# A change to a kernel

A Trainium2 kernel in raw Bass. Each change is traced through the code before it is run; then its result is given, and at the end why.

## The inputs

From the reference program:

~~~python
D_MODEL = 1024
BATCH = 1
SEQ = 256
DEPTH = 2
EPS = 1e-6
ROPE_THETA = 10000.0
D_FF = 2816
CONV_K = 4
BLOCK = 128
D_MIX = 2 * D_MODEL
SSD_WIDTH = D_MIX // 2
SSD_HEAD_DIM = 64
SSD_HEADS = SSD_WIDTH // SSD_HEAD_DIM
SSD_GROUPS = 2
SSD_STATE = 128
SSD_CONV_DIM = SSD_WIDTH + 2 * SSD_GROUPS * SSD_STATE
SSD_CHUNK = 128
ML_WIDTH = D_MIX - SSD_WIDTH
ML_HEADS = 4
ML_V_DIM = ML_WIDTH // ML_HEADS
ML_QK_DIM = ML_V_DIM // 2
ML_CHUNK = 128
HY_SPLITS = (SSD_WIDTH, SSD_CONV_DIM, SSD_HEADS, ML_HEADS * ML_QK_DIM, ML_HEADS * ML_QK_DIM,
             ML_WIDTH, ML_WIDTH, ML_HEADS, ML_HEADS)
HY_IN = sum(HY_SPLITS)
ATT_HEAD_DIM = 64
ATT_HEADS = D_MODEL // ATT_HEAD_DIM
IDX_HEADS = ATT_HEADS // 2
IDX_DIM = ATT_HEAD_DIM
TOPK_MAX = 256
SA_SPLITS = (ATT_HEADS * ATT_HEAD_DIM, ATT_HEAD_DIM, ATT_HEAD_DIM, IDX_HEADS * IDX_DIM, IDX_DIM, IDX_HEADS)
SA_IN = sum(SA_SPLITS)
N_EVEN = (DEPTH + 1) // 2
N_ODD = DEPTH // 2
GRID_W = 64
NA_HEADS = 8
NA_HEAD_DIM = 64
def setup_inputs(seed=0):
    out = dict(first_inputs(seed))
    for name, value in second_inputs(seed + 1).items():
        if name != "x":
            out[name + "_2"] = value
    return out
def setup_inputs(seed=0):
    import zlib
    import numpy as np
    out = dict(_drawn_inputs(seed))
    spreads = {}
    factors = {'hy_conv_b': 2.89,
     'hy_d_skip': 3.611,
     'hy_igate_bias': 64.0,
     'hy_mlstm_norm': 3.438,
     'sa_q_norm': 8.0,
     'sa_k_norm': 8.0,
     'na_q_norm_2': 8.0,
     'na_k_norm_2': 8.0,
     'na_rpb_2': 5.971,
     'gla_gf_up_2': 2.669,
     'gla_gf_bias_2': 22.546,
     'gla_gb_bias_2': 43.04,
     'gla_out_norm_2': 3.886,
     'mla_cq_norm_2': 8.0,
     'mla_ckv_norm_2': 8.0,
     'mla_q_norm_2': 8.0,
     'mla_k_norm_2': 8.0,
     'ffn2_norm_2': 2.696,
     'gla_gb_up_2': 8.0}
    for name, (base, spread) in spreads.items():
        noise = np.random.default_rng([zlib.crc32(name.encode()), seed]).standard_normal(out[name].shape)
        drawn = base * np.exp(spread * noise) if base else spread * noise
        out[name] = __import__('jax').numpy.asarray(drawn.astype(out[name].dtype))
    for name, factor in factors.items():
        out[name] = (out[name] * factor).astype(out[name].dtype)
    return out
~~~

## The kernel

This version passes the check below. Parts that the changes do not touch are left out, as marked.

~~~python
from contextlib import ExitStack
import concourse.bass as bass
import numpy as np
from concourse import mybir
F32 = mybir.dt.float32
F32R = mybir.dt.float32r
BF16 = mybir.dt.bfloat16
I32 = mybir.dt.int32
ALU = mybir.AluOpType
ACT = mybir.ActivationFunctionType
AX = mybir.AxisListType
P = 128
S = 256
TT = S // P
D = 1024
KD = D // P
# ... lines 17 to 21 left out
SLOTS = 4
# ... lines 23 to 25 left out
COLS = 256
# ... lines 27 to 34 left out
ML_H = 4
# ... lines 36 to 46 left out
SA_H, SA_IH, SA_D = 16, 8, 64
SA_IN = SA_H * SA_D + 2 * SA_D + SA_IH * SA_D + SA_D + SA_IH
SA_K, SA_V, SA_QI = 1024, 1088, 1152
SA_KI, SA_WI = SA_QI + SA_IH * SA_D, SA_QI + SA_IH * SA_D + SA_D
SA_TILES = (4, 5, 6, 0, 1, 2, 3)
SA_W = [min(COLS, SA_IN - i * COLS) for i in SA_TILES]
SA_ROW = P + S
# ... lines 54 to 68 left out
G_CW, G_CB, G_SSD, G_ML, G_GLA, G_CQ, G_CKV = 96, 144, 156, 164, 172, 174, 178
# ... lines 70 to 75 left out
C_ID, C_CAUS_T, C_INV = 0, 128, 256
# ... lines 77 to 117 left out
        self.next, self.uses, self.filled = 0, [0] * 4, [0] * 4
    def take(self, by_piece=False):
        b = self.next
        self.next = (b + 1) % 4
        self.uses[b] += 1
        self.filled[b] += not by_piece
        return b
class Thread:
    def __init__(self, e, step):
        self.e, self.step = e, step
        self.see, self.banks, self.piece = Tally(), Banks(), 0
    def link(self, ins):
        ins.then_inc(self.step, 1)
        self.e.wait_ge(self.step, self.see(self.step))
# ... lines 132 to 134 left out
def two_blocks(nc, A, out):
    with ExitStack() as ctx:
        def sb(name, shape, dt=F32, where=ctx):
            return where.enter_context(nc.sbuf_tensor(name, shape, dt))
        def sem(name):
            return ctx.enter_context(nc.semaphore(name))
        xT = sb("xT", [P, KD, S])
        hT = sb("hT", [P, 2, KD, S], F32R)
# ... lines 143 to 146 left out
        parts = (part_hi, part_lo)
# ... lines 148 to 154 left out
        gated_room = ctx.enter_context(nc.sbuf_tensor("gated_room", [P, 2048], F32))
# ... lines 156 to 165 left out
        squares = sb("squares", [P, 2048])
        sums = silu_gate[:, 0, 0:S]
        one_col = sb("one_col", [P, 1])
        root_col = sb("root_col", [P, TT])
# ... lines 170 to 173 left out
        stat = sb("stat", [P, 4, 32])
# ... lines 175 to 178 left out
        bank = ctx.enter_context(nc.psum_tensor("bank", [P, 4, 512], F32))
# ... lines 180 to 186 left out
        ctx.enter_context(nc.sbuf_tensor("later_room", [P, TT * SSD_W + ML_H * S], F32))
# ... lines 188 to 219 left out
        with ExitStack() as m:
# ... lines 221 to 224 left out
            with ExitStack() as g:
                sa = sb("sa", [P, TT, SA_IN], where=g)
                sa_kd = sb("sa_kd", [P, TT, 2, P], where=g)
# ... lines 228 to 237 left out
                sa_prob = sb("sa_prob", [P, 3, SA_ROW], where=g)
                sa_pT = sb("sa_pT", [P, 2, SA_ROW], where=g)
                sa_m = sb("sa_m", [P, 2, 2, TT], where=g)
# ... lines 241 to 279 left out
        taken = [sem(f"bank_taken{i}") for i in range(4)]
        piece_done = sem("piece_done")
        first_in, small_in, later_in, gains_in = sem("first_in"), sem("small_in"), sem("later_in"), sem("gains_in")
        x_in = [sem(f"x_in{i}") for i in range(2)]
        sa_score, sa_max, sa_exp, sa_norm = sem("sa_score_full"), sem("sa_max_ready"), sem("sa_exp_ready"), sem("sa_norm_ready")
        sa_flip, sa_flipped, sa_value = sem("sa_flip_full"), sem("sa_flipped"), sem("sa_value_full")
        sa_out_hi, sa_out_lo = sem("sa_out_hi"), sem("sa_out_lo")
        sa_mask, sa_diag_made, sa_summed = sem("sa_mask_ready"), sem("sa_diag_made"), sem("sa_index_summed")
# ... lines 288 to 317 left out
        norm_src, squares_ready = sem("norm_src"), sem("squares_ready")
        flip_src = sem("flip_src")
# ... lines 320 to 324 left out
        ident = const[:, C_ID:C_ID + P]
# ... lines 326 to 332 left out
        def halves(b, w=COLS):
            return bank[:, b, :].rearrange("p (a c) -> p a c", a=2)[:, :, 0:w]
# ... lines 335 to 340 left out
        def all_taken(t):
            for b in range(4):
                if t.banks.uses[b]:
                    t.e.wait_ge(taken[b], t.banks.uses[b])
        def claim(t, by_piece=False):
# ... lines 346 to 353 left out
        def load(t, src, i=None):
# ... lines 355 to 375 left out
        def split_lo(t, n, i=None):
            if n < len(PIECES):
                size = PIECES[n]
                t.e.wait_ge(hi_ready, later(n + 1, i, LOOP))
                t.e.tensor_tensor(part_lo[:, n % SLOTS, 0:size], raw[:, n % SLOTS, 0:size],
                                  part_hi[:, n % SLOTS, 0:size].bitcast(F32), ALU.subtract).then_inc(lo_ready, 1)
        def next_hi(t):
            t.piece += 1
            split_hi(t, t.piece - 1 + LEAD)
        def next_lo(t):
            t.piece += 1
            split_lo(t, t.piece - 1 + LEAD)
        def through(t):
            return SLOTS + t.piece
        def arrived(t, i=None, n=None):
            if n is None:
                n = t.piece
                t.piece += 1
            t.e.wait_ge(lo_ready, later(n + 1, i, LOOP))
            return n % SLOTS
        def slot_cols(s, part, w=COLS):
            return parts[part][:, s, 0:KD * w].rearrange("p (k c) -> p k c", k=KD)
        def slot_rows(s, part, n=D):
            return parts[part][:, s, 0:2 * n].rearrange("p (k c) -> p k c", k=2)
        PASSES = ((0, 0), (0, 1), (1, 0))
        def ffn_sync(t, wg, wu, wd):
# ... lines 402 to 405 left out
            n0 = t.piece
# ... lines 407 to 421 left out
        def ffn_up(t, c, s, which, between=None):
# ... lines 423 to 456 left out
        def down_tile(pe, rows_hl, moving, d, first, last):
            for g, w in PASSES:
                mm = pe.matmul(acc[:, d // 2, (d % 2) * S:(d % 2 + 1) * S], rows_hl(w)[:, d * P:(d + 1) * P], moving(g),
                               start=(first and d % 2 == 0 and g + w == 0), stop=(last and g == 1),
                               skip_group_check=True)
            return mm
        def ffn_down(pe, c, s, first=False, last=False):
# ... lines 464 to 470 left out
        def ffn_tensor(t, k):
# ... lines 472 to 478 left out
            n0 = t.piece
# ... lines 480 to 493 left out
            n0 = n0 + 6
# ... lines 495 to 507 left out
        def ffn_scalar(t, k):
            act = t.e
            n0 = t.piece
# ... lines 511 to 533 left out
        def ffn_vector(t, k):
            dve = t.e
            n0 = t.piece
# ... lines 537 to 579 left out
        def hT_waits(t):
            n, m = t.see(hT_ready, KD) - KD, t.see(hT_hi, KD) - KD
            return lambda k: t.e.wait_ge(hT_hi, m + k + 1), lambda k: t.e.wait_ge(hT_ready, n + k + 1)
# ... lines 583 to 596 left out
        def pre_scalar(t, at):
# ... lines 598 to 603 left out
            act.activation(squares[:, :], xT[:, :, :].rearrange("p k s -> p (k s)"), ACT.Square).then_inc(x_squares, 1)
            if t.piece:
                next_hi(t)
        def root_row_scalar(t):
            act = t.e
            act.wait_ge(root_row_full, t.see(root_row_full))
            act.activation(root_row[:, :], acc[:, 1, 0:S], ACT.Copy).then_inc(root_row_ready, 1)
            act.wait_ge(root_row_ready, t.see(root_row_ready))
        def acc_filled(t, b, all_told=False):
            if b < 3 or all_told:
                t.e.wait_ge(acc_full, t.see(acc_full))
            else:
                t.e.wait_ge(piece_done, SLOTS + t.piece + 2)
        def add_vector(t, b, scale):
# ... lines 618 to 626 left out
            dve.sem_inc(acc_taken, 1)
            t.see(acc_taken)
        def pre_vector(t, at, scale):
# ... lines 630 to 632 left out
            def low(b):
                dve.wait_ge(hT_hi, t.see(hT_hi, 2))
                for k in (2 * b, 2 * b + 1):
                    dve.scalar_tensor_tensor(hT[:, 1, k, :], xT[:, k, :], gain[:, at + k:at + k + 1],
                                             hT[:, 0, k, :].bitcast(F32), ALU.mult, ALU.subtract).then_inc(hT_ready, 1)
# ... lines 638 to 645 left out
        def sums_vector(t):
# ... lines 647 to 650 left out
            dve.tensor_tensor(sums[:, :], squares[:, 0:S], squares[:, S:2 * S], ALU.add).then_inc(sums_ready, 1)
        def root_col_vector(t):
# ... lines 653 to 656 left out
            dve.tensor_tensor(root_col[:, :], y, w, ALU.mult).then_inc(root_col_ready, 1)
        def rms_scalar(t, src, n, d):
            act = t.e
            act.wait_ge(norm_src, t.see(norm_src))
# ... lines 661 to 665 left out
            act.activation(sq, src, ACT.Square).then_inc(squares_ready, 1)
            t.see(squares_ready)
        def root_vector(t, total, d, last_factor=False):
            dve = t.e
            o, n = total.offset % 32, total.shape[-1]
            v, y, w = (stat[:, j, o:o + n] for j in (1, 2, 3))
            t.link(dve.tensor_scalar(v, total, 1.0 / d, EPS, ALU.mult, ALU.add))
            t.link(dve.tensor_scalar(y.bitcast(I32), v.bitcast(I32), -0.5, float(0x5f3759df), ALU.mult, ALU.add))
            def weight():
                if n == 1:
                    t.link(dve.scalar_tensor_tensor(w, y, y, v, ALU.mult, ALU.mult))
                else:
                    t.link(dve.tensor_tensor(w, y, y, ALU.mult))
                    t.link(dve.tensor_tensor(w, w, v, ALU.mult))
            weight()
            t.link(dve.scalar_tensor_tensor(total, w, 0.375, w, ALU.mult, ALU.mult))
            t.link(dve.scalar_tensor_tensor(total, w, -1.25, total, ALU.mult, ALU.add))
            t.link(dve.scalar_tensor_tensor(y, total, 1.875, y, ALU.add, ALU.mult))
            weight()
            t.link(dve.tensor_scalar(w, w, -0.5, 1.5, ALU.mult, ALU.add))
            if last_factor:
                return y, w
            t.link(dve.tensor_tensor(y, y, w, ALU.mult))
            return y
        def squares_wanted(t):
            t.e.sem_inc(norm_src, 1)
            t.see(norm_src)
        def mean_root_vector(t, n, d, behind_sum=None, wanted=False):
# ... lines 694 to 696 left out
            dve.wait_ge(squares_ready, t.see(squares_ready))
            t.link(dve.tensor_reduce(stat[:, 0, 0:n], squares[:, 0:n * d].rearrange("p (n d) -> p n d", n=n), AX.X,
                                     ALU.add))
            y = root_vector(t, stat[:, 0, 0:n], d)
# ... lines 701 to 703 left out
        def rms_vector(t, src, n, d, behind_sum=None, wanted=False):
            dve = t.e
            y = mean_root_vector(t, n, d, behind_sum, wanted)
            if len(src.shape) == 3:
                yb = y.unsqueeze(2).to_broadcast([P, n, d])
            else:
# ... lines 710 to 724 stand in the diff
                    t.banks.take()
                    continue
                b = filled(t)
                ks = range(k0, min(k0 + 2, n))
                if not callable(scale):
                    parts = [(dst[0:rows_out, k0:k0 + len(ks), :],
                              bank[0:rows_out, b, 0:len(ks) * S].rearrange("p (k s) -> p k s", s=S), scale)]
                else:
                    parts = [(dst[0:rows_out, k, :], bank[0:rows_out, b, (k - k0) * S:(k - k0 + 1) * S], scale(k))
                             for k in ks]
                for o, i, g in parts:
                    if mine == 0:
                        ins = t.e.activation(o, i, ACT.Copy, scale=1.0 if g is None else g)
# ... lines 738 to 740 left out
        def flip_scalar(t, dst, n, scale=None, rows_out=P):
            flip_out(t, dst, n, scale, rows_out, 0)
        def flip_alone_scalar(t, dst, n):
            for k0 in range(0, n, 2):
                m = min(2, n - k0)
                b = filled(t)
                t.e.activation(dst[:, k0:k0 + m, :], bank[:, b, 0:m * S].rearrange("p (k s) -> p k s", s=S), ACT.Copy)\
                    .then_inc(taken[b], 1)
        def flip_alone_vector(t, n):
            t.e.sem_inc(flip_src, 1)
            for k0 in range(0, n, 2):
                t.banks.take()
        def flip_vector(t, dst, n, scale=None, rows_out=P):
            t.e.sem_inc(flip_src, 1)
# ... lines 755 to 757 left out
        def split_flip_scalar(t, dst, n, scale=None):
# ... lines 759 to 766 left out
        def split_flip_vector(t, dst, n, scale=None, signal=True):
            if signal:
                t.e.sem_inc(flip_src, 1)
# ... lines 770 to 780 left out
        def project_tensor(t, widths, feature_major=False, h_waits=None, root=False):
            pe = t.e
            for i, w in enumerate(widths):
                s = arrived(t)
                b = claim(t, by_piece=True)
                for a in range(2):
                    def product(k, p, q, first, last):
                        if feature_major:
                            return pe.matmul(bank[:, b, a * S:(a + 1) * S], slot_cols(s, q)[:, k, a * P:(a + 1) * P],
                                             hT[:, p, k, :], start=first, stop=last)
                        return pe.matmul(bank[:, b, a * COLS:a * COLS + w], hT[:, p, k, a * P:(a + 1) * P],
                                         slot_cols(s, q, w)[:, k, :], start=first, stop=last)
                    if h_waits and a == 0:
                        for ks, low in ((range(0, 6), False), (range(0, 4), True), (range(6, KD), False), (range(4, KD), True)):
                            for k in ks:
                                h_waits[low](k)
                                if low:
                                    mm = product(k, 1, 0, False, k == KD - 1)
                                else:
                                    product(k, 0, 0, k == 0, False)
                                    product(k, 0, 1, False, False)
                    else:
                        for k in range(KD):
                            for p, q in PASSES:
                                mm = product(k, p, q, k == 0 and p + q == 0, k == KD - 1 and p == 1)
                    if root and i == 1 and a == 0:
                        root_col_tensor(t)
                mm.then_inc(piece_done, 1)
                if root and i == 1:
                    root_row_tensor(t)
                h_waits = None
        def project_scalar(t, dsts, func=ACT.Copy):
            for dst in dsts:
                b = t.banks.take(by_piece=True)
                next_hi(t)
                t.e.wait_ge(piece_done, through(t))
                for a in range(TT):
                    ins = t.e.activation(dst[:, a, :], halves(b, dst.shape[-1])[:, a, :], func,
                                         scale=root_col[:, a:a + 1])
                ins.then_inc(taken[b], 1)
        def project_vector(t, n):
            for _ in range(n):
                t.banks.take(by_piece=True)
                next_lo(t)
# ... lines 825 to 828 left out
        def project_rows_vector(t, dsts, scale=1.0):
            dve = t.e
            for dst in dsts:
                b = t.banks.take(by_piece=True)
                next_lo(t)
                dve.wait_ge(piece_done, through(t))
                dve.scalar_tensor_tensor(dst, halves(b), scale, root_rows(2), ALU.mult, ALU.mult).then_inc(taken[b], 1)
                dve.wait_ge(taken[b], t.banks.uses[b])
# ... lines 837 to 878 left out
        def out_piece(t, actT, k0, first=False, last=False):
# ... lines 880 to 888 left out
        def hybrid_tensor(t):
# ... lines 890 to 1047 left out
            def flip(src, made, ks=range(0, 8, 2)):
                written = []
# ... lines 1050 to 1073 left out
        def hybrid_scalar(t):
            act = t.e
            silu_of = lambda lo, hi: act.activation(conv[:, lo:hi, :], conv[:, lo:hi, :], ACT.Silu)
            def taps(i):
                act.wait_ge(hy_rows_in, i + 1)
                for k in (2 * XBC_TILES[i], 2 * XBC_TILES[i] + 1):
                    ins = act.activation(conv[:, k, :], xbc[:, k, 0:S], ACT.Identity,
                                         bias=gain[:, G_CB + k:G_CB + k + 1], scale=gain[:, G_CW + k:G_CW + k + 1])
# ... lines 1082 to 1126 left out
            def decays(dst, bias, h, slot_free=None):
# ... lines 1128 to 1130 left out
                for j in range(2):
                    for c in range(TT):
                        o = j * S + c * P
                        ins = act.activation(dst[:, o:o + P], bank[:, b, o:o + P], ACT.Exp,
                                             bias=bias[:, c, h + j:h + j + 1])
# ... lines 1136 to 1166 left out
            def values(c, heads):
                for h in heads:
# ... lines 1169 to 1173 left out
                    act.activation(junk[:, h, :], bank[:, b, 0:ML_V], ACT.Square,
                                   accum_out=stat[:, 0, 8 + c * ML_H + h:9 + c * ML_H + h]).then_inc(taken[b], 1)
            def squares_of(g):
                act.wait_ge(hy_gated, g + 1)
                for a in range(TT):
                    ins = act.activation(zg[:, a, g * 512:(g + 1) * 512], xs[:, a, g * 512:(g + 1) * 512], ACT.Square,
                                         accum_out=stat[:, 0, 2 * a + g:2 * a + g + 1])
                ins.then_inc(hy_squares, 1)
# ... lines 1182 to 1205 left out
        def hybrid_vector(t):
# ... lines 1207 to 1230 left out
            first = []
# ... lines 1232 to 1264 left out
            for c in range(TT):
                cc = slice(c * P, (c + 1) * P)
                last = c * P + P - 1
# ... lines 1268 to 1301 left out
            def take():
                b = t.banks.take()
                return evicted(b)
# ... lines 1305 to 1315 left out
            dve.tensor_tensor(xde.rearrange("p (h d) -> p h d", h=SSD_H), xd[:, 0, :].rearrange("p (h d) -> p h d", h=SSD_H),
                              cols[:, 0, 32:48].unsqueeze(2).to_broadcast([P, SSD_H, 64]), ALU.mult).then_inc(hy_xde, 1)
# ... lines 1318 to 1369 left out
            dve.tensor_tensor(kw[:, :, :], bank_of(b).rearrange("p (h n) -> p h n", h=ML_H),
                              cols[:, 0, 56:60].unsqueeze(2).to_broadcast([P, ML_H, P]), ALU.mult).then_inc(taken[b], 1)
# ... lines 1372 to 1396 left out
            dve.sem_inc(hy_roots, 1)
# ... lines 1398 to 1414 left out
            y = root_vector(t, total, ML_V)
            t.link(dve.tensor_tensor(hden[:, 1, :], hden[:, 1, :], y, ALU.mult))
            o_banks.append(evicted(t.banks.take(by_piece=True)))
            next_lo(t)
# ... lines 1419 to 1427 left out
            next_lo(t)
            split_flip_vector(t, hT, 8, gain_col(G_ML), signal=False)
            for _ in range(5):
                next_lo(t)
        def sparse_sync(t):
            for i, w in zip(SA_TILES, SA_W):
                load_cols(t, A["sa_w_in"][0], i * COLS, w)
            for r in range(0, 8, 2):
                load_rows(t, A["sa_w_out"][0], r)
# ... lines 1437 to 1443 stand in the diff
                for a, o, n in SA_PARTS:
                    mm = pe.matmul(bank[:, b, o:o + n], sa_qiT[r:r + 64, h // 2, a * P:(a + 1) * P],
                                   sa_kiT[r:r + 64, 0, 0:n], start=True, stop=True)
                mm.then_inc(full[b], 1)
                made.append((taken[b], t.banks.uses[b]))
            return made
        def out_rows_tensor(t, k0):
            pe = t.e
            s = arrived(t)
            for d in range(KD):
# ... lines 1454 to 1470 stand in the diff
            pe.wait_ge(sa_diag_made, 1)
            for h in range(SA_IH):
                pe.wait_ge(*made[h])
                for a, o, n in SA_PARTS:
# ... lines 1475 to 1485 stand in the diff
                    if i > 1:
# ... lines 1487 to 1493 stand in the diff
                        mm = pe.matmul(bank[:, b, o:o + n], sa_qT[lo(i):lo(i) + 64, i // 2, a * P:(a + 1) * P],
                                       sa_kT[lo(i):lo(i) + 64, 0, 0:n], start=False, stop=True, skip_group_check=True)
                    mm.then_inc(sa_score, 1)
                if i == SA_H // 2 - 1:
                    pe.wait_ge(flip_src, t.see(flip_src))
                    for k in range(4):
                        for a in range(TT):
                            o = (k % 2) * S + a * P
                            mm = pe.transpose(acc[:, k // 2, o:o + P], sa[:, a, (k + 4) * P:(k + 5) * P], ident)
                    mm.then_inc(sa_late_full, 1)
                if i in OUT_STEPS:
                    if i == OUT_STEPS[0]:
                        acc_is_free(t)
                    pe.wait_ge(sa_out_lo, i - 4)
                    out_rows_tensor(t, 2 * OUT_STEPS.index(i))
                h = i - 2
                if 0 <= h < SA_H:
                    pe.wait_ge(sa_norm, h + 1)
# ... lines 1512 to 1531 stand in the diff
                return lambda part: dst[r:r + 64, part, h // 2, :], r, 64
            return at
        def head_views(ap, at, heads, d=64):
            v = ap[:, :, at:at + heads * d].rearrange("p a (h d) -> p a h d", d=d)
            return v
        def index_scalar(t, h0):
            for h in range(h0, h0 + 4):
                b = filled(t)
                t.e.activation(sa_index[:, h, :], bank[:, b, 0:SA_ROW], ACT.Relu,
                               scale=float(SA_IH) ** -0.5 * float(SA_D) ** -0.5).then_inc(taken[b], 1)
        def flip_scaled_scalar(t, dst, n, scale=1.0):
            for k0 in range(0, n, 2):
                m = min(2, n - k0)
# ... lines 1545 to 1611 stand in the diff
            n0 = t.piece
# ... lines 1613 to 1623 stand in the diff
                dve.tensor_tensor(v[:, :, :, 0:32], tmp[0], tmp[1], ALU.subtract)
                t.link(dve.tensor_tensor(v[:, :, :, 32:64], tmp[2], tmp[3], ALU.add))
            plain = (cos, sin, sin, cos)
            gained = [sa_rope[:, n, :, :] for n in range(4)]
            root_col_vector(t)
            dve.wait_ge(later_in, later_loaded(0))
            t.see(root_row_ready)
            dve.tensor_copy(sa_ident[:, :], ident)
            g_lo, g_hi = (rows[:, R_SAQ + n:R_SAQ + n + 32].unsqueeze(1).to_broadcast([P, TT, 32]) for n in (0, 32))
# ... lines 1633 to 1639 stand in the diff
            for n in range(2):
# ... lines 1641 to 1659 stand in the diff
            joined(v, 1)
# ... lines 1661 to 1679 stand in the diff
            t.link(ins)
            for _ in range(TOPK // 8):
                for a, o, n in SA_PARTS:
                    ins = dve.max(sa_m8[:, a, :], sa_sc[:, o:o + n])
                t.link(ins)
# ... lines 1685 to 1687 left out
            t.link(dve.tensor_scalar(sa_sc[:, :], sa_sc[:, :], 0.5 * TAKEN_KEY, NEG, ALU.is_gt, ALU.mult))
            for a, o, n in SA_PARTS:
                ins = dve.tensor_tensor(sa_bias[:, o:o + n], sa_sc[:, o:o + n], late(C_CAUS + a * S, n), ALU.add)
            ins.then_inc(sa_mask, 1)
            for i in range(SA_H + 3):
# ... lines 1693 to 1701 stand in the diff
                    t.link(dve.reciprocal(sa_r[:, h % 2, :], sa_m[:, h % 2, 1, :]))
                    for a, o, n in SA_PARTS:
# ... lines 1704 to 1729 stand in the diff
            def load_z(tiles):
                for i in tiles:
                    load_cols(t, A["w_in_2"][l], i * COLS, min(COLS, Z_IN - i * COLS))
            def load_gates(n):
# ... lines 1734 to 1754 left out
        def flip_banks(t, src, n, rows_out=P, order=None):
# ... lines 1756 to 1765 left out
        def gate_scalar(t, n):
# ... lines 1767 to 1771 left out
            act.wait_ge(piece_done, through(t))
# ... lines 1773 to 1776 left out
        def branch_tensor(t, k0):
# ... lines 1778 to 1790 left out
            mm.then_inc(piece_done, 1)
        def branch_halves_tensor(t, k0):
# ... lines 1793 to 1805 left out
            mm.then_inc(piece_done, 1)
        def combine(t, n):
            dve = t.e
            for a in range(TT):
                if a == 0:
                    dve.wait_ge(acc_full, t.see(acc_full))
                else:
                    dve.wait_ge(piece_done, through(t))
# ... lines 1814 to 1817 left out
            dve.sem_inc(acc_taken, 4)
            t.see(acc_taken, 4)
            dve.sem_inc(gt_free, 1)
        def combine_half(t, n):
# ... lines 1822 to 1824 left out
            else:
                dve.wait_ge(piece_done, through(t))
# ... lines 1827 to 1834 left out
            dve.sem_inc(acc_taken, 2)
            t.see(acc_taken, 2)
        def na_tensor(t, l):
            pe = t.e
            base = NA_H * l
            lo = lambda h: 64 * (h % 2)
# ... lines 1841 to 1896 left out
        def na_scalar(t, l):
# ... lines 1898 to 1919 left out
            def exponential(i):
                act.wait_ge(na_max, base + i + 1)
                for a in range(TT):
                    ins = act.activation(soft[:, i % 3, a, :], soft[:, i % 3, a, :], ACT.Exp,
                                         bias=soft_m[:, i % 2, 0, a:a + 1], accum_out=soft_m[:, i % 2, 1, a:a + 1])
# ... lines 1925 to 2158 left out
        def mla_scalar(t, l):
# ... lines 2160 to 2165 left out
            for i in range(MLA_H + 3):
                if i < MLA_H:
                    b = filled(t)
                    act.wait_ge(mla_max, MLA_H * l + i + 1)
                    for a in range(TT):
                        ins = act.activation(soft[:, i % 3, a, :], bank[:, b, a * S:(a + 1) * S], ACT.Exp,
                                             bias=soft_m[:, i % 2, 0, a:a + 1], accum_out=soft_m[:, i % 2, 1, a:a + 1],
# ... lines 2173 to 2306 left out
            def written(n=1):
                act.wait_ge(*evicted(t, (t.banks.next - n) % 4))
# ... lines 2309 to 2437 left out
            def turn(lo, hi, table, out_lo, out_hi, tmp):
                for n, v in enumerate((lo, hi, lo, hi)):
                    ins = dve.tensor_tensor(tmp[n], v, table(n), ALU.mult)
                t.link(ins)
                dve.tensor_tensor(out_lo, tmp[0], tmp[1], ALU.subtract)
                t.link(dve.tensor_tensor(out_hi, tmp[2], tmp[3], ALU.add))
# ... lines 2444 to 2758 left out
~~~

## The check

Each version is built for the chip and then run in the instruction-level simulator with its race detector on. The run must end, and the outputs must be finite and agree with the reference within bounds. A version can fail by a data race, a semaphore race, a deadlock, NaN or inf, wrong values, a read of memory that it has not written, or a refusal by the build. The simulator fills memory that was never written with NaN and refuses most reads of bytes that still belong to an earlier tile. The race detector takes semaphore waits and drains, with what follows from them, as order. Queue order serves between TensorE's matmuls and transposes, except in the row-tile case below; on another engine it does not order a compute instruction's write after an earlier compute instruction's read, whatever the distance. It also counts as data races, when nothing orders them, two engines on one PSUM bank and 32-partition quadrant, reads included; two matmuls from different row tiles of one tiling mode into one bank and quadrant; and two Pool instructions in which different Q7 cores both read or both write the same 16 partitions, the cores being counted from each operand's start partition. A wait on an engine's compute instruction covers its earlier compute instructions. Most reads of SBUF or PSUM bytes last written under another tensor's name are refused, padding included.

## Change 1, to the kernel above

~~~diff
--- before.py
+++ after.py
@@ -710,15 +710,17 @@
                 yb = y.rearrange("p (a n) -> p a n", a=TT).unsqueeze(3).to_broadcast([P, TT, n // TT, d])
             t.link(dve.tensor_tensor(src, src, yb, ALU.mult))
         def flip_tensor(t, src, n, rows_out=P, order=None):
-            pe = t.e
+            pe, out = t.e, []
             pe.wait_ge(flip_src, t.see(flip_src))
             for k0 in range(0, n, 2):
                 b = claim(t)
+                out.append((taken[b], t.banks.uses[b]))
                 for k in range(k0, min(k0 + 2, n)):
                     for a in range(TT):
                         o = (k - k0) * S + a * P
                         mm = pe.transpose(bank[0:rows_out, b, o:o + P], src(k, a), ident if order is None else order)
                 mm.then_inc(full[b], 1)
+            return out
         def flip_out(t, dst, n, scale, rows_out, mine):
             for k0 in range(0, n, 2):
                 if (k0 // 2) % 2 != mine:
@@ -1437,7 +1439,6 @@
         SA_PARTS = ((0, 0, P), (1, P, S))
         def index_tensor(t, h0):
             pe, made = t.e, []
-            all_taken(t)
             for h in range(h0, h0 + 4):
                 b = claim(t)
                 r = 64 * (h % 2)
@@ -1454,17 +1455,33 @@
                 for k in (k0, k0 + 1):
                     mm = down_tile(pe, lambda w: slot_rows(s, w)[:, k - k0, :], lambda g: hT[:, g, k, :], d, k == 0,
                                    k == KD - 1)
-                if k0 == KD - 2 and d in (1, 3, 5):
+            mm.then_inc(piece_done, 1)
+        OUT_STEPS = (8, 12, 16)
+        HI_STEPS = (8, 8, 12, 16)
+        LOW_STEPS = (7, 8, 8, 12, 12)
+        def head_banks(t):
+            b = (t.banks.next - 1) % 4
+            return ((b + 1) % 4, (b + 2) % 4), (b + 3) % 4, b
+        def out_rows_tail(t):
+            pe = t.e
+            s = arrived(t)
+            order = [(d, k) for k in (6, 7) for d in range(4)] + [(d, k) for d in range(4, KD) for k in (6, 7)]
+            for d, k in order:
+                if k == 7 and d == 0:
+                    pe.wait_ge(sa_out_lo, SA_H)
+                mm = down_tile(pe, lambda w: slot_rows(s, w)[:, k - 6, :], lambda g: hT[:, g, k, :], d, False, k == KD - 1)
+                if k == 7 and d in (1, 3, 5):
                     mm.then_inc(acc_full, 1)
             mm.then_inc(piece_done, 1)
-        OUT_STEPS = (8, 12, 16)
-        LOW_STEPS = (7, 9, 11, 13, 14)
         def sparse_tensor(t):
             pe = t.e
             all_taken(t)
-            project_tensor(t, SA_W[0:5], h_waits=hT_waits(t), root=True)
-            flip_tensor(t, lambda k, a: sa[:, a, SA_QI + k * P:SA_QI + (k + 1) * P], 4)
-            flip_tensor(t, lambda k, a: sa_kd[:, a, 1, :], 1)
+            project_tensor(t, SA_W[0:4], h_waits=hT_waits(t), root=True)
+            index_in = flip_tensor(t, lambda k, a: sa[:, a, SA_QI + k * P:SA_QI + (k + 1) * P], 4)
+            index_in += flip_tensor(t, lambda k, a: sa_kd[:, a, 1, :], 1)
+            project_tensor(t, SA_W[4:5])
+            for evicted_at in index_in:
+                pe.wait_ge(*evicted_at)
             made = index_tensor(t, 0) + index_tensor(t, 4)
             pe.wait_ge(acc_taken, 4 * t.acc_uses)
             pe.wait_ge(root_row_ready, t.roots)
@@ -1475,11 +1492,15 @@
                     mm = pe.matmul(acc[:, 2, o:o + n], sa_diag[:, a, h, :], sa_index[:, h, o:o + n],
                                    start=(h == 0 and a == 0), stop=(h == SA_IH - 1), skip_group_check=True)
             mm.then_inc(sa_summed, 1)
-            project_tensor(t, SA_W[5:7])
-            flip_tensor(t, lambda k, a: sa_kd[:, a, 0, :], 1)
-            flip_tensor(t, lambda k, a: sa[:, a, k * P:(k + 1) * P], 4)
-            all_taken(t)
+            project_tensor(t, SA_W[5:6])
+            heads_in_flips = flip_tensor(t, lambda k, a: sa_kd[:, a, 0, :], 1)
+            heads_in_flips += flip_tensor(t, lambda k, a: sa[:, a, k * P:(k + 1) * P], 4)
+            project_tensor(t, SA_W[6:7])
+            for evicted_at in heads_in_flips:
+                pe.wait_ge(*evicted_at)
             pe.wait_ge(sa_mask, 1)
+            score_banks, flip_bank, value_bank = head_banks(t)
+            last_piece = (taken[value_bank], t.banks.uses[value_bank])
             lo = lambda h: 64 * (h % 2)
             for i in range(SA_H + 3):
                 if i < SA_H:
@@ -1487,7 +1508,7 @@
                         pe.wait_ge(sa_exp, i - 1)
                     if i == SA_H // 2:
                         pe.wait_ge(sa_late_taken, 1)
-                    b = i % 2
+                    b = score_banks[i % 2]
                     pe.matmul(bank[:, b, 0:SA_ROW], sa_ident[:, :], sa_bias[:, :], start=True, stop=False,
                               skip_group_check=True)
                     for a, o, n in SA_PARTS:
@@ -1512,20 +1533,22 @@
                     if h:
                         pe.wait_ge(sa_flipped, h)
                     for n, o in enumerate((0, P, 2 * P)):
-                        mm = pe.transpose(bank[:, 2, o:o + P], sa_prob[:, h % 3, o:o + P], ident)
+                        mm = pe.transpose(bank[:, flip_bank, o:o + P], sa_prob[:, h % 3, o:o + P], ident)
                     mm.then_inc(sa_flip, 1)
                 h = i - 3
                 if h >= 0:
                     pe.wait_ge(sa_flipped, h + 1)
+                    if h == 0:
+                        pe.wait_ge(*last_piece)
                     if h > 1:
                         pe.wait_ge(sa_out_lo, h - 1)
                     r = lo(h)
-                    pe.matmul(bank[r:r + 64, 3, 0:S], sa[:, 0, SA_V:SA_V + SA_D], sa_pT[:, h % 2, 0:S],
+                    pe.matmul(bank[r:r + 64, value_bank, 0:S], sa[:, 0, SA_V:SA_V + SA_D], sa_pT[:, h % 2, 0:S],
                               start=True, stop=False, skip_group_check=True)
-                    pe.matmul(bank[r:r + 64, 3, P:S], sa[:, 1, SA_V:SA_V + SA_D], sa_pT[:, h % 2, S:SA_ROW],
+                    pe.matmul(bank[r:r + 64, value_bank, P:S], sa[:, 1, SA_V:SA_V + SA_D], sa_pT[:, h % 2, S:SA_ROW],
                               start=False, stop=True, skip_group_check=True).then_inc(sa_value, 1)
-            pe.wait_ge(sa_out_lo, SA_H)
-            out_rows_tensor(t, 6)
+            pe.wait_ge(sa_out_lo, SA_H - 2)
+            out_rows_tail(t)
         def pair_of(dst):
             def at(h):
                 r = 64 * (h % 2)
@@ -1545,67 +1568,87 @@
                 b = filled(t)
                 t.e.activation(dst[:, k0:k0 + m, :], bank[:, b, 0:m * S].rearrange("p (k s) -> p k s", s=S), ACT.Copy,
                                scale=scale).then_inc(taken[b], 1)
+        def head_root(h):
+            return stat[:, 2, 16 * (h // 8):16 * (h // 8) + 16].rearrange("p (a n) -> p n a", a=TT)[:, h % 8, :]
         def sparse_scalar(t):
             act = t.e
             tiles = [sa[:, :, i * COLS:i * COLS + w] for i, w in zip(SA_TILES, SA_W)]
+            n0 = t.piece
             act.wait_ge(root_col_ready, t.see(root_col_ready))
-            project_scalar(t, tiles[0:1])
-            root_row_scalar(t)
-            project_scalar(t, tiles[1:3])
-            def written():
-                b = (t.banks.next - 1) % 4
-                act.wait_ge(taken[b], t.banks.uses[b])
+            def out_of(j):
+                b = t.banks.take(by_piece=True)
+                act.wait_ge(piece_done, SLOTS + n0 + j + 1)
+                for a in range(TT):
+                    ins = act.activation(tiles[j][:, a, :], halves(b, SA_W[j])[:, a, :], ACT.Copy, scale=root_col[:, a:a + 1])
+                ins.then_inc(taken[b], 1)
+                return taken[b], t.banks.uses[b]
             def squares_of(tile, at):
                 return act.activation(squares[:, 0:1024].rearrange("p (a n d) -> p a n d", a=TT, d=64)[:, :, at:at + 4, :],
                                       tile.rearrange("p a (n d) -> p a n d", d=64), ACT.Square)
-            written()
-            act.activation(squares[:, 1024:1024 + TT * 64].rearrange("p (a d) -> p a d", a=TT), sa[:, :, SA_K:SA_K + 64],
-                           ACT.Square)
-            for a in range(TT):
+            def diagonals(a):
                 for h in range(SA_IH):
                     ins = act.activation(sa_diag[:, a, h, :], ident, ACT.Copy, scale=sa[:, a, SA_WI + h:SA_WI + h + 1])
-            ins.then_inc(sa_diag_made, 1)
-            project_scalar(t, tiles[3:4])
-            written()
-            squares_of(tiles[3], 0)
-            project_scalar(t, tiles[4:5])
-            written()
-            squares_of(tiles[4], 4).then_inc(squares_ready, 1)
-            t.see(squares_ready)
+                return ins
+            next_hi(t)
+            out_of(0)
+            root_row_scalar(t)
+            next_hi(t)
+            out_of(1)
+            written = out_of(2)
+            next_hi(t)
+            act.wait_ge(*written)
+            act.activation(squares[:, 1024:1024 + TT * 64].rearrange("p (a d) -> p a d", a=TT), sa[:, :, SA_K:SA_K + 64],
+                           ACT.Square).then_inc(squares_ready, 1)
+            diagonals(0)
+            first = out_of(3)
             flip_scaled_scalar(t, sa_qiT, 4)
             flip_scaled_scalar(t, sa_kiT, 1)
+            diagonals(1).then_inc(sa_diag_made, 1)
+            act.wait_ge(*first)
+            squares_of(tiles[3], 0)
+            next_hi(t)
+            second = out_of(4)
+            act.wait_ge(*second)
+            squares_of(tiles[4], 4).then_inc(squares_ready, 1)
             index_scalar(t, 0)
             index_scalar(t, 4)
-            project_scalar(t, tiles[5:7])
-            written()
+            next_hi(t)
+            act.activation(gated_room[:, 0:1], ident[:, 0:1], ACT.Exp)
+            third = out_of(5)
+            act.wait_ge(*third)
             act.wait_ge(norm_src, t.see(norm_src))
             squares_of(tiles[5], 0)
-            squares_of(tiles[6], 4).then_inc(squares_ready, 1)
-            t.see(squares_ready)
             flip_scaled_scalar(t, sa_kT, 1)
             flip_scaled_scalar(t, sa_qT[:, 0:4, :], 4, float(SA_D) ** -0.5)
+            next_hi(t)
+            last = out_of(6)
+            act.wait_ge(*last)
+            squares_of(tiles[6], 4).then_inc(squares_ready, 1)
+            t.see(squares_ready, 3)
+            score_banks, flip_bank, value_bank = head_banks(t)
             for i in range(SA_H + 3):
                 if i < SA_H:
                     act.wait_ge(sa_max, i + 1)
                     for a, o, n in SA_PARTS:
-                        ins = act.activation(sa_prob[:, i % 3, o:o + n], bank[:, i % 2, o:o + n], ACT.Exp,
-                                             bias=sa_m[:, i % 2, 0, a:a + 1], accum_out=sa_m[:, i % 2, 1, a:a + 1])
+                        ins = act.activation(sa_prob[:, i % 3, o:o + n], bank[:, score_banks[i % 2], o:o + n], ACT.Exp,
+                                             bias=sa_m[:, i % 2, 0, a:a + 1], scale=head_root(i)[:, a:a + 1],
+                                             accum_out=sa_m[:, i % 2, 1, a:a + 1])
                     ins.then_inc(sa_exp, 1)
                 if i == SA_H // 2 - 1:
                     act.wait_ge(sa_late_full, 1)
                     act.activation(sa_qT[:, 4:8, :].rearrange("p (b k) s -> p b (k s)", b=2), acc[:, 0:2, :], ACT.Copy,
                                    scale=float(SA_D) ** -0.5).then_inc(sa_late_taken, 1)
-                if i in OUT_STEPS:
+                for _ in range(HI_STEPS.count(i)):
                     next_hi(t)
                 h = i - 2
                 if 0 <= h < SA_H:
                     act.wait_ge(sa_flip, h + 1)
-                    act.activation(sa_pT[:, h % 2, :], bank[:, 2, 0:SA_ROW], ACT.Copy).then_inc(sa_flipped, 1)
+                    act.activation(sa_pT[:, h % 2, :], bank[:, flip_bank, 0:SA_ROW], ACT.Copy).then_inc(sa_flipped, 1)
                 h = i - 3
                 if h >= 0:
                     act.wait_ge(sa_value, h + 1)
                     r = 64 * (h % 2)
-                    act.activation(hT[r:r + 64, 0, h // 2, :], bank[r:r + 64, 3, 0:S], ACT.Copy).then_inc(sa_out_hi, 1)
+                    act.activation(hT[r:r + 64, 0, h // 2, :], bank[r:r + 64, value_bank, 0:S], ACT.Copy).then_inc(sa_out_hi, 1)
         def sparse_vector(t):
             dve = t.e
             cos, sin = rope1[:, 0, :, :], rope1[:, 1, :, :]
@@ -1613,11 +1656,14 @@
             def temps(heads):
                 return [sa_rt[:, n * TT * heads * 32:(n + 1) * TT * heads * 32]
                         .rearrange("p (a h c) -> p a h c", a=TT, h=heads) for n in range(4)]
-            def turn(v, heads, tables):
-                tmp = temps(heads)
-                lo, hi = v[:, :, :, 0:32], v[:, :, :, 32:64]
-                for n, src in enumerate((lo, hi, lo, hi)):
-                    ins = dve.tensor_tensor(tmp[n], src, tables[n].unsqueeze(2).to_broadcast([P, TT, heads, 32]), ALU.mult)
+            def turn(v, heads, tables, parts=(0, 1, 2, 3), some=None):
+                some = some or slice(0, heads)
+                n_some = some.stop - some.start
+                tmp = [x[:, :, some, :] for x in temps(heads)]
+                lo, hi = v[:, :, some, 0:32], v[:, :, some, 32:64]
+                for n in parts:
+                    ins = dve.tensor_tensor(tmp[n], (lo, hi)[n % 2], tables[n].unsqueeze(2).to_broadcast([P, TT, n_some, 32]),
+                                            ALU.mult)
                 t.link(ins)
             def joined(v, heads):
                 tmp = temps(heads)
@@ -1633,7 +1679,8 @@
             for n, (table, g) in enumerate(((cos, g_lo), (sin, g_hi), (sin, g_lo), (cos, g_hi))):
                 ins = dve.tensor_tensor(sa_rope[:, n, :, :], table, g, ALU.mult)
             t.link(ins)
-            project_vector(t, 3)
+            project_vector(t, 2)
+            t.banks.take(by_piece=True)
             all_taken(t)
             turn(head_views(sa, SA_QI, SA_IH + 1), SA_IH + 1, plain)
             joined(head_views(sa, SA_QI, SA_IH + 1), SA_IH + 1)
@@ -1641,19 +1688,13 @@
                 ins = dve.tensor_copy(sa_kd[:, :, 1, n * 64:(n + 1) * 64], sa[:, :, SA_KI:SA_KI + 64])
             t.link(ins)
             dve.sem_inc(flip_src, 2)
-            project_vector(t, 1)
-            t.banks.take(by_piece=True)
-            for _ in range(3 + 4 + 4):
-                t.banks.take()
             dve.wait_ge(squares_ready, t.see(squares_ready))
-            dve.tensor_reduce(stat[:, 0, 16:18], squares[:, 1024:1024 + TT * 64].rearrange("p (a d) -> p a d", a=TT), AX.X,
-                              ALU.add)
-            t.link(dve.tensor_reduce(stat[:, 0, 0:16], squares[:, 0:1024].rearrange("p (n d) -> p n d", n=16), AX.X, ALU.add))
-            dve.sem_inc(norm_src, 1)
-            y = root_vector(t, stat[:, 0, 0:18], 64)
+            t.link(dve.tensor_reduce(stat[:, 0, 16:18], squares[:, 1024:1024 + TT * 64].rearrange("p (a d) -> p a d", a=TT),
+                                     AX.X, ALU.add))
+            y = root_vector(t, stat[:, 0, 16:18], 64)
             v = head_views(sa, SA_K, 1)
             k_rows = sa[:, :, SA_K:SA_K + 64]
-            t.link(dve.tensor_tensor(k_rows, k_rows, y[:, 16:18].unsqueeze(2).to_broadcast([P, TT, 64]), ALU.mult))
+            t.link(dve.tensor_tensor(k_rows, k_rows, y.unsqueeze(2).to_broadcast([P, TT, 64]), ALU.mult))
             t.link(dve.tensor_tensor(v, v, rows[:, R_SAK:R_SAK + 64].unsqueeze(1).unsqueeze(1)
                                      .to_broadcast([P, TT, 1, 64]), ALU.mult))
             turn(v, 1, plain)
@@ -1661,19 +1702,31 @@
             for n in range(2):
                 ins = dve.tensor_copy(sa_kd[:, :, 0, n * 64:(n + 1) * 64], k_rows)
             t.link(ins)
-            def rooted(h0):
-                q = head_views(sa, h0 * 64, 8)
-                t.link(dve.tensor_tensor(q, q, y[:, 0:16].rearrange("p (a n) -> p a n", a=TT).unsqueeze(3)
-                                         .to_broadcast([P, TT, 8, 64]), ALU.mult))
+            dve.sem_inc(flip_src, 1)
             first, second = head_views(sa, 0, 8), head_views(sa, 512, 8)
-            rooted(0)
-            turn(first, 8, gained)
-            joined(first, 8)
-            dve.sem_inc(flip_src, 2)
-            for _ in range(2):
-                t.banks.take(by_piece=True)
+            b = t.banks.take(by_piece=True)
+            dve.wait_ge(taken[b], t.banks.uses[b])
+            turn(first, 8, gained, some=slice(0, 4))
+            next_lo(t)
+            next_lo(t)
             for _ in range(3):
                 t.banks.take()
+            b = t.banks.take(by_piece=True)
+            dve.wait_ge(taken[b], t.banks.uses[b])
+            turn(first, 8, gained, some=slice(4, 8))
+            dve.wait_ge(squares_ready, t.see(squares_ready))
+            joined(first, 8)
+            dve.sem_inc(flip_src, 1)
+            t.link(dve.tensor_reduce(stat[:, 0, 0:16], squares[:, 0:1024].rearrange("p (n d) -> p n d", n=16), AX.X, ALU.add))
+            dve.sem_inc(norm_src, 1)
+            root_vector(t, stat[:, 0, 0:16], 64)
+            for _ in range(4 + 4):
+                t.banks.take()
+            t.banks.take(by_piece=True)
+            for _ in range(3):
+                t.banks.take()
+            t.banks.take(by_piece=True)
+            score_banks, flip_bank, value_bank = head_banks(t)
             dve.wait_ge(sa_summed, 1)
             for a, o, n in SA_PARTS:
                 ins = dve.tensor_tensor(sa_sc[:, o:o + n], acc[:, 2, o:o + n], late(C_CAUS + a * S, n), ALU.add)
@@ -1693,9 +1746,10 @@
                 if i < SA_H:
                     dve.wait_ge(sa_score, i + 1)
                     for a, o, n in SA_PARTS:
-                        ins = dve.tensor_reduce(sa_m[:, i % 2, 0, a:a + 1], bank[:, i % 2, o:o + n], AX.X, ALU.max,
-                                                negate=True)
-                    ins.then_inc(sa_max, 1)
+                        ins = dve.tensor_reduce(sa_m[:, i % 2, 0, a:a + 1], bank[:, score_banks[i % 2], o:o + n], AX.X,
+                                                ALU.max, negate=True)
+                    t.link(ins)
+                    dve.tensor_tensor(sa_m[:, i % 2, 0, :], sa_m[:, i % 2, 0, :], head_root(i), ALU.mult).then_inc(sa_max, 1)
                 h = i - 1
                 if 0 <= h < SA_H:
                     dve.wait_ge(sa_exp, h + 1)
@@ -1704,26 +1758,25 @@
                         ins = dve.tensor_scalar(sa_prob[:, h % 3, o:o + n], sa_prob[:, h % 3, o:o + n],
                                                 sa_r[:, h % 2, a:a + 1], None, ALU.mult)
                     ins.then_inc(sa_norm, 1)
-                if i == 1:
+                if i == 2:
                     dve.wait_ge(squares_ready, t.see(squares_ready))
-                    t.link(dve.tensor_reduce(stat[:, 0, 0:16], squares[:, 0:1024].rearrange("p (n d) -> p n d", n=16), AX.X,
+                    t.link(dve.tensor_reduce(stat[:, 0, 16:32], squares[:, 0:1024].rearrange("p (n d) -> p n d", n=16), AX.X,
                                              ALU.add))
-                if i == 2:
-                    y = root_vector(t, stat[:, 0, 0:16], 64)
                 if i == 3:
-                    rooted(8)
-                if i == 4:
-                    turn(second, 8, gained)
-                if i == 5:
+                    root_vector(t, stat[:, 0, 16:32], 64)
+                if i in (4, 5):
+                    turn(second, 8, gained, ((0, 1), (2, 3))[i - 4])
+                if i == 6:
                     joined(second, 8)
                     dve.sem_inc(flip_src, 1)
-                if i in LOW_STEPS:
-                    split_lo(t, n0 + 7 + LOW_STEPS.index(i))
+                for n, step in enumerate(LOW_STEPS):
+                    if step == i:
+                        split_lo(t, n0 + 7 + n)
                 h = i - 3
                 if h >= 0:
                     dve.wait_ge(sa_out_hi, h + 1)
                     r = 64 * (h % 2)
-                    dve.tensor_tensor(hT[r:r + 64, 1, h // 2, :], bank[r:r + 64, 3, 0:S],
+                    dve.tensor_tensor(hT[r:r + 64, 1, h // 2, :], bank[r:r + 64, value_bank, 0:S],
                                       hT[r:r + 64, 0, h // 2, :].bitcast(F32), ALU.subtract).then_inc(sa_out_lo, 1)
             t.piece = n0 + 9
         def triple_sync(t, l):
~~~

### Trace

1. The hunks in order.
 - `flip_tensor` returns (taken, uses) pairs.
 - `index_tensor` loses `all_taken`.
 - `out_rows_tensor` loses its `acc_full` branch. `out_rows_tail`, `HI_STEPS` and `head_banks` appear, and `LOW_STEPS` changes.
 - `sparse_tensor`: projections split 4, 1, 1, 1 around the flips; attention banks become computed ones.
 - `sparse_scalar`: new order of evictions, squares and diagonals; a one-column Exp into `gated_room`; Exp takes `scale=head_root(i)`.
 - `sparse_vector`: K root separate, q roots left in `stat[:, 2, :]`, `turn` in parts, sa_max multiplied by the root, new split steps.

2. Bank rotation. PE takes 4 pieces, 2+1 flips, 1 piece, 8 index, 1 piece, 1+2 flips, 1 piece: 21. ACT: `out_of(0..3)`, 2+1, `out_of(4)`, 4+4, `out_of(5)`, 1+2, `out_of(6)`: 21, same kinds. DVE: 2 in `project_vector`, 1, 1, 3, 1, 8, 1, 3, 1: 21, same kinds. `head_banks` therefore agrees on all three engines.

3. Do the attention banks start free? If the last piece sits in b, takes 18 to 20 sit in b+1, b+2, b+3, which are the score and flip banks. `heads_in_flips` waits exactly these evictions. The value bank is b; `pe.wait_ge(*last_piece)` at h=0 covers ACT's eviction. `index_tensor` needs `sa_qiT` and `sa_kiT` complete: `index_in` holds three evictions and all are waited. Each index head still claims its bank. Head h and h+4 share r, so no foreign row tile meets in a bank.

4. flip_src. DVE gives +2, +1 (kd 0), +1 (first), +1 (second) = 5 over the start. PE consumes two for the index, one for kd 0, one for q, one at i=7. Each value stands behind the write it needs: `t.link(ins)` after the kd copy, then the increment; `joined(first, 8)` precedes the fourth.

5. squares. ACT increments at K, at tiles[4], at tiles[6]: 3. DVE sees 1, 2, 3 (the last at i=2). Could DVE overwrite q while ACT squares it? `turn(first...)` writes only temps; `joined(first, 8)` follows the wait for 2, and that covers tile 3 as an earlier ACT instruction. ACT overwrites `squares[:, 0:512]` with tiles[5] only after `norm_src`, incremented after the linked reduce. K lives at 1024:1152, apart. ACT's reads of sa wait on `written`, `first`, `second`, `third`, `last`, so same-engine write and read are ordered. K rows change only after squares_ready 1.

6. Reads by DVE of ACT's evictions: `turn(first, some=slice(0,4))` follows a wait on piece 3's taken, and slice(4,8) follows piece 4's. Second half follows squares_ready 3. Temps: for some=0:4 and 4:8 the four temps are sliced over disjoint heads of the 8-head layout, which `joined(first, 8)` reads whole. At i=4 parts 0,1; at i=5 parts 2,3; joined at i=6. `(lo, hi)[n % 2]` gives lo, hi, lo, hi as before.

7. Roots. `root_vector(stat[:, 0, 0:16])` has o=0, y in `stat[:, 2, 0:16]`; the second has o=16. `head_root(h)` takes columns 16*(h//8)+a*8+h%8, matching the (a n d) layout of squares. K's y at 16:18 is consumed before the second root overwrites it. Root 2 is made at i=3, first used at i=8. ACT reads it after sa_max, incremented by a DVE op that reads the same column.

8. Values. Raw score times root equals the old score since rope and gain act linearly within a row and the root is one number per row and head. `negate=True` gives -max; times a positive root it is -max of scaled scores. The bias NEG is scaled as well; NEG is in a left-out line, and the root is positive, so a masked key stays far below for any ordinary NEG. The reduce is linked before the in-place multiply. `sa_m` slot i%2 was last read by exp i-2, awaited at step i-1. An ACT [P,1] scale and bias are legal by the Trainium skill's ScalarE page.

9. Pieces. Old DVE made four `next_lo` calls, then five splits from n0+7, so LEAD is 3. New: 2+2, then n0+7 at i=7, n0+8 and n0+9 at 8, n0+10 and n0+11 at 12. ACT: six `next_hi` before the loop (n0+3..n0+8), then n0+9, n0+10 at 8, n0+11 at 12, n0+12 at 16: ten, as before (7+3). `out_of(j)` waits SLOTS+n0+j+1, the old value of through.

10. Does a split wait for ever? Lo n0+9 at DVE i=8 needs hi from ACT i=8, whose slot was piece n0+5, done before the loop. Lo n0+11 at i=12 needs hi n0+11, slot of piece n0+7; PE finishes it at i=8, needing lo n0+7 (i=7) and sa_out_lo 4 (value head 3, i=6). Hi n0+12 at 16 needs piece n0+8, PE i=12, with sa_out_lo 8. PE i=16 uses n0+9, tail n0+10, both split. Before the loop, PE piece 5 needs lo n0+5, which DVE makes after piece 3's eviction; ACT reaches that eviction without DVE. Lo n0+6 needs the fourth `next_hi`, after the index flips that depend on flip_src 2. No cycle.

11. Late flip: PE i=7 waits flip_src 5, made at DVE i=6 after sa_exp 6 and sa_out_hi 4, both fed by PE i=6. ACT's i=7 wait on sa_late_full follows. It closes.

12. Tail. `SA_H - 2` = 14 covers k=6 (heads 12, 13); the wait for 16 stands before the first k=7. acc_full comes at d=1, 3, 5 with k=7; by d=1 the tiles d=0,1 of acc bank 0 are complete and PE does not return there. Three increments plus piece_done match `acc_filled`. Sa_out_lo 16 also covers ACT and DVE reads of the shared banks before the next phase claims them.

13. The diagonals: two halves, one increment after the second, covered in ACT order; the WI columns are not touched by `turn`, and `written` stands before the first read. `gated_room[:, 0:1]` gets exp(0) or exp(1), finite. Its other users are in left-out lines; printed lines show no reader here, and DVE's later writes follow sa_exp.

14. The riskiest new accesses are the computed value bank, closed by `pe.wait_ge(*last_piece)`, and `joined(first, 8)` over tiles ACT squares, closed by the squares_ready wait before it. The remaining doubt lies in the unseen NEG and `gated_room` users. The forecast is that the version passes.

Verdict before the run: it passes the check (chance of passing: 78 in 100).

### Result

The version passed the check. It also gave the right result on a Trainium2 chip.

## Why change 1 passed

A near version failed with a data race:

~~~text
RaceCondition: Single-core race (core 0)
WRITE(sa) without proper synchronization with prior op READ(sa) which is Activation instruction #407, but this WRITE is only synchronized with Activation instructions through #398.
Prior Instruction I-1982 : ACT Activation wait:S[bank_taken0]>=20 out=[dt.float32@squares_set+256:[[2048, 128], [512, 2], [1, 256]]] in=[dt.float32@sa_set+256:[[3472, 128], [1736, 2], [1, 256]], 0, 1, 0] func=ActivationFunctionType.Square  update:S[squares_ready]++1
[cut]
~~~

From that version to this one (the hunks that bear on the fault; one other is left out):

~~~diff
--- before.py
+++ after.py
@@ -1609,8 +1609,8 @@
             next_hi(t)
             second = out_of(4)
+            act.wait_ge(*second)
+            squares_of(tiles[4], 4).then_inc(squares_ready, 1)
             index_scalar(t, 0)
             index_scalar(t, 4)
-            act.wait_ge(*second)
-            squares_of(tiles[4], 4).then_inc(squares_ready, 1)
             next_hi(t)
             act.activation(gated_room[:, 0:1], ident[:, 0:1], ACT.Exp)
@@ -1702,24 +1704,23 @@
             t.link(ins)
             dve.sem_inc(flip_src, 1)
-            next_lo(t)
             first, second = head_views(sa, 0, 8), head_views(sa, 512, 8)
             b = t.banks.take(by_piece=True)
-            rows_written = [(taken[b], t.banks.uses[b])]
+            dve.wait_ge(taken[b], t.banks.uses[b])
+            turn(first, 8, gained, some=slice(0, 4))
+            next_lo(t)
+            next_lo(t)
             for _ in range(3):
                 t.banks.take()
             b = t.banks.take(by_piece=True)
-            rows_written.append((taken[b], t.banks.uses[b]))
-            for tile_written in rows_written:
-                dve.wait_ge(*tile_written)
-            turn(first, 8, gained)
+            dve.wait_ge(taken[b], t.banks.uses[b])
+            turn(first, 8, gained, some=slice(4, 8))
+            dve.wait_ge(squares_ready, t.see(squares_ready))
             joined(first, 8)
             dve.sem_inc(flip_src, 1)
-            next_lo(t)
-            for _ in range(4 + 4):
-                t.banks.take()
-            dve.wait_ge(squares_ready, t.see(squares_ready))
             t.link(dve.tensor_reduce(stat[:, 0, 0:16], squares[:, 0:1024].rearrange("p (n d) -> p n d", n=16), AX.X, ALU.add))
             dve.sem_inc(norm_src, 1)
             root_vector(t, stat[:, 0, 0:16], 64)
+            for _ in range(4 + 4):
+                t.banks.take()
             t.banks.take(by_piece=True)
             for _ in range(3):
~~~

The easiest place to break is DVE's in-place rotation of the first eight q heads, because ACT squares those same columns of `sa` for the norm. `turn(first, 8, gained, ...)` only reads `sa` and writes temporaries. `joined(first, 8)` writes `sa`, and just before it stands `dve.wait_ge(squares_ready, t.see(squares_ready))`. That is the second value, given by `squares_of(tiles[4], 4).then_inc(squares_ready, 1)`. It also covers ACT's earlier `squares_of(tiles[3], 0)`.

The near version waited only on the two bank evictions before `joined(first, 8)`, and its wait on squares_ready came after. Its message fits. The prior read at `sa_set+256`, written to `squares_set+256` with `S[squares_ready]++1`, is the Square of tiles[4]. In that version ACT issued it after the index evictions. Eight of these fit exactly between #398, the last instruction DVE was ordered behind (likely the end of `out_of(4)`), and #407. The message does not name the writing instruction; `joined(first, 8)` is likely.

The rule is from the check and the message: an eviction semaphore orders the eviction and what precedes it, not a later read by the same engine. Moving the Square before `index_scalar` would not order it alone; the moved wait does.

The trace in hindsight. The forecast was right. Step 5 decided it: "`joined(first, 8)` follows the wait for 2".

False words:
- Step 5, "squares[:, 0:512]": tiles[5] fills columns 0:256 and 512:768, the two `a` blocks being 512 apart.
- Step 10, "ACT reaches that eviction without DVE": it needs root_col_ready and lo n0+3, both from DVE, but both issued before DVE's wait, so no cycle follows.
- Step 11, "after sa_exp 6 and sa_out_hi 4": the increment precedes that wait; only sa_out_hi 3 has been awaited. "Both fed by PE i=6" is also wrong for sa_exp 6, which is the exponential of head 5 and needs only the scores of PE i=5. What DVE awaits from PE i=6 before the increment is sa_score 7. The loop still closes.

Step 8 rested on the left-out NEG, step 13 on left-out users of `gated_room`. The passing run settles both for this check.

To carry over. When evictions, squares and an in-place rotation of the same rows are re-ordered across two engines, check that the writer is ordered after the last reader, for instance by a wait on its semaphore or on that of a later compute instruction of its engine, not merely after the eviction that filled the rows.
